# Two-layer transformer trunk: gated delta net, sparse attention, convolved feed-forward

A Trainium2 kernel in Tile, and a series of changes to it. Each change is traced through the code, then its result is given.

Every projection streams weight tiles by DMA, splits each into `hi` and `lo` parts on ScalarE and VectorE, and accumulates their products in `mm` banks of PSUM; `gemm_t_steps` and `gemm_steps` are generators that can be advanced in pieces. The delta-net layer loops over eight groups: `keys`, `values` and `zgate` project, `front` builds decays and Gram products, and `substitute` inverts the diagonal blocks. `finish` then runs `solve` and `outputs` of one group together with `mixes` of the next, advanced through `self.inter` between projection matmuls. Data dependencies and pool slots order the buffers, while `behind` and `after` add edges that place small TensorE work after a chosen projection matmul. In the last group `ahead` starts two blocks of the `gdn_w_o` projection, with `self.loose` set for the first three rounds.

## The inputs

The reference program's inputs, by name, type and shape:

~~~text
x: float32 [1, 256, 2048]
p: float32 [2, 1, 256, 256]
gdn_w_in: float32 [1, 2048, 12352]
gdn_conv_w: float32 [1, 4, 8192]
gdn_a_log: float32 [1, 32]
gdn_dt_bias: float32 [1, 32]
gdn_norm_g: float32 [1, 128]
gdn_w_o: float32 [1, 4096, 2048]
dsa_w_in: float32 [1, 2048, 5264]
dsa_kidx_ln_g: float32 [1, 128]
dsa_kidx_ln_b: float32 [1, 128]
dsa_w_o: float32 [1, 2048, 2048]
rel_bias: float32 [32, 16]
ln1_g: float32 [2, 2048]
ln1_b: float32 [2, 2048]
ffn_w_gate: float32 [2, 2048, 5120]
ffn_w_up: float32 [2, 2048, 5120]
ffn_conv_w: float32 [2, 3, 5120]
ffn_w_down: float32 [2, 5120, 2048]
ln2_g: float32 [2, 2048]
ln2_b: float32 [2, 2048]
ple_w_proj: float32 [2, 256, 2048]
ple_w_gate: float32 [2, 2048, 2048]
~~~

## The kernel

This version passes the check below. Parts that the changes do not touch are left out, as marked.

~~~python
import itertools
import math
from contextlib import ExitStack
import numpy as np
import concourse.bass as bass
from concourse import mybir
F32 = mybir.dt.float32
F32R = mybir.dt.float32r
I32 = mybir.dt.int32
AF = mybir.ActivationFunctionType
ALU = mybir.AluOpType
PSUM = bass.MemoryType.PSUM
DRAM = bass.MemoryType.DRAM
P = 128
S = 256
D = 2048
KT = D // P
D_FF = 5120
ALPHA = 4.0 ** 0.25
LN_EPS = 1e-5
RMS_EPS = 1e-6
BIG = 3.0e38
SENT = -3.4e38
NR = 383
W_AHEAD = 1000
C_IDENT, C_TRI, C_QMIN, C_XINIT, C_ONES, C_REP, C_BLK, C_CMIN, C_CAUSAL = 0, 128, 256, 384, 640, 768, 896, 900, 1028
N_CONST = 1156
def constants():
# ... lines 29 to 47 left out
    return c, (np.arange(32)[:, None] == b[None, :]).astype(np.float32)
def bcast(ap, n, axis):
    dims = [list(x) for x in ap.ap]
    dims.insert(axis, [0, n])
    return bass.AP(tensor=ap.tensor, offset=ap.offset, ap=dims)
class Trunk:
    def __init__(self, nc, tc, ctx, t):
        self.low_last = False
        self.nc, self.tc, self.t = nc, tc, t
        pool = lambda **k: ctx.enter_context(tc.tile_pool(**k))
# ... lines 58 to 66 left out
        self.ident = self.const.tile([P, P], F32, tag="ident", name="ident")
        cst = self.cst = self.cp.tile([P, C_CMIN - P], F32, tag="cst", name="cst")
        self.tri = cst[:, C_TRI - P:C_TRI - P + P]
        self.xinit = cst[:, C_XINIT - P:C_XINIT - P + 256]
        self.ones = cst[:, C_ONES - P:C_ONES - P + P]
        self.rep = cst[:, C_REP - P:C_REP - P + P]
        self.blk = cst[:, C_BLK - P:C_BLK - P + 4]
        self.qmin = cst[:, C_QMIN - P:C_QMIN - P + P]
        self.xT = self.xtp.tile([P, KT, 2, S], F32R, tag="xT", name="xT")
        self.loose = False
        self.first, self.ready, self.inter = (), {}, iter(())
    def after(self, ins, to, sync=False):
        kind = mybir.DependencyClass.Sync if sync else mybir.DependencyClass.NoSync
        self.tc.add_manual_dep(ins.ins, to.ins.name, mybir.DependencyInfo(kind, mybir.DependencyReason.DATA),
                               reason="order")
    def behind(self, ins):
        self.after(ins, self.tail if self.loose else self.recent)
        return ins
    def weights(self, src, rows, nk, *cols, own=None):
        key = (src.tensor.name, src.offset, rows, cols)
        if key in self.ready:
            return self.ready.pop(key)
        nc = self.nc
        shape = [P, nk, sum(n for _, n in cols)]
        raw = self.wp.tile(shape, F32, tag="raw", name="raw")
        o = 0
        for c0, n in cols:
            nc.sync.dma_start(out=raw[:, :, o:o + n],
                              in_=src[rows:rows + nk * P, c0:c0 + n].rearrange("(k p) n -> p k n", p=P))
            o += n
        hi, lo = own or (self.hl.tile(shape, F32R, tag=k, name=k) for k in ("hi", "lo"))
        with self.tc.high_priority(offset=W_AHEAD):
            act = nc.scalar.activation(hi, raw, AF.Copy)
            ins = nc.vector.tensor_tensor(lo, raw, hi.bitcast(F32), op=ALU.subtract)
        if self.first:
            for y, to in zip((act, ins), self.first):
                self.after(y, to)
            self.first = ()
        self.split_by = act, ins
        return hi, lo
    def early(self, *args, own=None):
        src, rows, nk, *cols = args
        self.ready[src.tensor.name, src.offset, rows, tuple(cols)] = self.weights(*args, own=own)
    def gemm_t_steps(self, src, c0, n, x, done, kt=KT):
        nc = self.nc
        for c in range(c0, c0 + n, 256):
            w = min(256, c0 + n - c)
            nt = [(o, min(P, w - o)) for o in range(0, w, P)]
            ps = [self.mm.tile([P, 512], F32, tag="mm", name="mm_ps") for _ in nt]
            nk = 1024 // w
            for k0 in range(0, kt, nk):
                hi, lo = self.weights(src, k0 * P, nk, (c, w))
                turns = ("lo", "hi") if k0 and self.low_last else ("hi", "lo")
                self.low_last = turns[1] == "lo"
                for part in turns:
                    stop = part == turns[1]
                    for k in range(nk):
                        last = stop and k0 + k == kt - 1
                        for (o, m), q in zip(nt, ps):
                            if part == "hi":
                                ins = nc.tensor.matmul(q[:m, :], hi[:, k, o:o + m],
                                                       x[:, k0 + k].rearrange("p a b -> p (a b)"),
                                                       start=k0 + k == 0, stop=last)
                            else:
                                ins = nc.tensor.matmul(q[:m, S:], lo[:, k, o:o + m], x[:, k0 + k, 0, :],
                                                       start=False, stop=last)
                        self.tail = self.recent = ins
                        if k == nk - 1 or (part == "hi" and k % 2):
                            next(self.inter, None)
                if k0 + nk < kt:
                    yield
            for (o, m), q in zip(nt, ps):
                done((c - c0 + o) // P, q[:m, :])
            yield
    def gemm_steps(self, src, c0, n, x, kt, done, also=(), end=1, held=None, pin=False):
        nc = self.nc
        cols = ((c0, n), *also)
        n = sum(m for _, m in cols)
        ps = [self.mm.tile([P, 512], F32, tag="mm", name="b_ps") for _ in range(2)]
        nk = min(1 << (1024 // n).bit_length() - 1, kt)
        starts = list(range(0, kt, nk))
        for group in [[k0] for k0 in starts[:-end]] + [starts[-end:]]:
            last = group[-1] == starts[-1]
            parts = []
            for k0 in group:
                m = min(nk, kt - k0)
                hi, lo = self.weights(src, k0 * P, m, *cols)
                parts += [(k0 + k, hi[:, k, :], lo[:, k, :]) for k in range(m)]
            if last and held is not None:
                held()
            behind = self.last if last and (pin or held is not None) else None
            for halves in ((0,), (1,)) if last else (range(2),):
                for k, hi, lo in parts:
# ... lines 160 to 174 left out
    def parted(self, pool, name, n):
        a = self.big.tile([P, 32, 2, S], F32R, tag="big", name=name + "A")
        b = pool.tile([P, n - 32, 2, S], F32R, tag=name + "B", name=name + "B") if n > 32 else None
        return lambda k: a[:, k] if k < 32 else b[:, k - 32]
    @staticmethod
    def go_(*steps):
        steps = list(steps)
        while steps:
            steps = [g for g in steps if next(g, steps) is not steps]
    def gemm_t(self, *args):
        self.go_(self.gemm_t_steps(*args))
    def gemm(self, *args, **how):
        self.go_(self.gemm_steps(*args, **how))
    def fold(self, pool, out, ps):
        nc = self.nc
        m = ps.shape[0]
        t = pool.tile([P, S], F32, tag="fold", name="fold", bufs=2)
        nc.scalar.activation(t[:m], ps[:, S:], AF.Copy)
        nc.vector.tensor_tensor(out, ps[:, :S], t[:m], op=ALU.add)
    def split(self, hi, lo, src):
        return (self.nc.scalar.activation(hi, src, AF.Copy),
                self.nc.vector.tensor_tensor(lo, src, hi.bitcast(F32), op=ALU.subtract))
    def to_xT(self, xT, x, a, k0, to=None):
        ps = self.sp.tile([P, 4, P], F32, tag="sp", name="t_ps")
        for k in range(4):
            self.turned = self.nc.tensor.transpose(ps[:, k], x[:, k * P:(k + 1) * P], self.ident)
            if to is not None:
                self.after(self.turned, to)
        return self.split(xT[:, k0:k0 + 4, 0, a * P:(a + 1) * P], xT[:, k0:k0 + 4, 1, a * P:(a + 1) * P], ps)
    def rows(self, pool, src, n, tag, bufs=1, start=None):
        r = pool.tile([P, n], F32, tag=tag, name=tag, bufs=bufs)
        ins = self.nc.gpsimd.dma_start(out=r, in_=bass.AP(tensor=src.tensor, offset=src.offset, ap=[[0, P], [1, n]]))
        if start is not None:
            self.after(ins, start, sync=True)
        return r
    def residual(self, xb, ps, st):
        self.nc.vector.scalar_tensor_tensor(xb, xb, ALPHA, ps, op0=ALU.mult, op1=ALU.add)
        self.nc.vector.bn_stats(st, xb)
    def moments(self, pool, st, eps):
        nc = self.nc
        mv = pool.tile([P, 2], F32, tag="mv", name="mv", bufs=4)
        nc.vector.bn_aggr(mv, st)
        nc.vector.tensor_scalar(mv[:, 1:2], mv[:, 1:2], eps, None, op0=ALU.add)
        return mv[:, 0:1], self.rsqrt(pool, mv[:, 1:2], 1)
    def rsqrt(self, pool, z, n):
        nc = self.nc
        y = pool.tile([P, n], F32, tag=f"rs{n}", name=f"rs{n}", bufs=4)
        t = pool.tile([P, n], F32, tag=f"rt{n}", name=f"rt{n}", bufs=2)
# ... lines 223 to 231 left out
    def scale_of(self, pool, st, a):
        nc = self.nc
        mv = pool.tile([P, 2], F32, tag="lmv", name="lmv", bufs=2)
        w = pool.tile([P, 4], F32, tag="lw", name="lw", bufs=2)
# ... lines 236 to 247 left out
    def layer_norm(self, pool, g, b, gb, copies):
        nc, x, xT = self.nc, self.x, self.xT
        (_, r0, nm0), (m1, r1, _) = self.scales
        with self.tc.high_priority():
# ... lines 252 to 255 left out
            for k0 in range(0, KT, 2):
# ... lines 257 to 263 left out
                ps = self.sp.tile([P, 2, S], F32, tag="bk" if k0 % 4 else "sp", name="n_ps")
# ... lines 265 to 269 left out
                xb = pool.tile([P, 2, S], F32, tag="xb", name="xb", bufs=2)
# ... lines 271 to 287 left out
        def affine(pool, nb, start, bufs=1):
            cs = slice(nb * 512, (nb + 1) * 512)
            gr, br = (self.rows(pool, r[cs], 512, k, bufs, start) for r, k in ((g, "lng"), (b, "lnb")))
            def apply(halves=range(2)):
                for a in halves:
                    nc.vector.tensor_tensor(x[:, a, cs], x[:, a, cs], gr, op=ALU.mult)
                    nc.vector.tensor_tensor(x[:, a, cs], x[:, a, cs], br, op=ALU.add)
            return apply
        return affine
    def gdn_gates(self, pool, w, gk):
        nc, t = self.nc, self.t
        ab, dt, al, gr = w[:64, 0:S], w[:, 256:288], w[:, 288:320], w[:64, 320:448]
        def done(n, ps):
            with self.tc.high_priority():
                self.fold(pool, ab, ps)
# ... lines 303 to 305 left out
        ps = self.sp.tile([P, 2, 64], F32, tag="sp", name="ab_ps")
# ... lines 307 to 324 left out
        self.beta = gk.tile([P, 2, 32], F32, tag="beta", name="beta")
# ... lines 326 to 328 left out
        self.gc = gk.tile([P, 2, 32], F32, tag="gc", name="gc")
        self.ngc = gk.tile([P, 2, 32], F32, tag="ngc", name="ngc")
        self.gout = gk.tile([P, 32], F32, tag="go", name="go")
        g64 = g.rearrange("p a h -> p (a h)")
        pc = self.sp.tile([P, 256], F32, tag="sp", name="gc_ps")
# ... lines 334 to 340 left out
        self.grow = self.dr.tile([64, P], F32, tag="grow", name="grow", bufs=1)
        nc.gpsimd.dma_start(out=self.grow, in_=gr)
    def gdn(self, ahead):
        nc, tc, t = self.nc, self.tc, self.t
        oT = self.oT = self.big.tile([P, 32, 2, S], F32R, tag="big", name="oT")
        with tc.tile_pool(name="gk", bufs=1) as gk, tc.tile_pool(name="gw", bufs=1) as pool:
            cw = gk.tile([P, 4, 64], F32, tag="cw", name="cw")
            ng = gk.tile([P, 1], F32, tag="ng", name="ng")
            xs = [pool.tile([P, 4, S], F32, tag=k, name="x_in", bufs=2 if k == "qd" else 1)
                  for k in ("qd", "qd", "zs", "u")]
            w = pool.tile([P, 1024], F32, tag="L", name="gates")
            def load(nb):
                k0 = 4 * nb
                if not nb:
                    src, shape = t["gdn_w_in"], [P, 4, 256]
                    raw = self.wp.tile(shape, F32, tag="raw", name="raw")
                    tiles = [self.hl.tile(shape, F32R, tag=k, name=k) for k in ("hi", "lo")]
# ... lines 358 to 379 left out
    def gdn_groups(self, pool, gk, cw, ng, oT, load, gates, ahead):
        nc, t = self.nc, self.t
        w_in = t["gdn_w_in"]
        pm = pool.tile([P, 2, 4, P], F32, tag="pm", name="pm")
        nc.gpsimd.memset(pm, 0.0)
        LB = pool.tile([P, 2, 6, P], F32, tag="LB", name="LB")
        nc.gpsimd.memset(LB, 0.0)
        pair = lambda c, b: (0, 3, 5)[c] + b - c - 1
        pads = [pool.tile([P, 3 + S], F32, tag=f"pd{i}", name=f"pd{i}") for i in range(2)]
# ... lines 389 to 393 left out
        def conv(n0, out):
            def done(n, ps):
                pd = pads[n % 2]
                self.fold(pool, pd[:, 3:], ps)
                ac = pool.tile([P, S], F32, tag="ac", name="ac", bufs=2)
# ... lines 399 to 403 left out
                block = lambda a: ac[:, a * P:(a + 1) * P].rearrange("p (b i) -> p b i", b=4)
                for o, c in zip(o, (block(0), block(1))) if isinstance(o, list) else ((o, ac),):
                    nc.scalar.activation(o, c, AF.Tanh, scale=0.5)
                    nc.vector.scalar_tensor_tensor(o, o, 1.0, c, op0=ALU.add, op1=ALU.mult)
            return done
        def decays(s):
            g = s["g"]
            dm = s["qd"] = pool.tile([P, 2, 4, P], F32, tag="qd", name="qd", bufs=2)
            nc.sync.dma_start(out=dm, in_=bass.AP(tensor=self.grow.tensor, offset=self.grow.offset + 4 * g * P,
                                                    ap=[[0, P], [32 * P, 2], [1, 4 * P]]))
            L = s["L"] = pool.tile([P, 4, 2, P], F32, tag="L", name="L")
            for a in range(2):
                for h in h4:
                    ins = nc.scalar.activation(L[:, h, a], dm[:, a, h], AF.Relu,
                                               bias=self.ngc[:, a, 4 * g + h:4 * g + h + 1])
                    if g:
                        self.behind(ins)
                nc.scalar.activation(L[:, :, a], L[:, :, a], AF.Exp, scale=-1.0)
        def causal(s):
            g, dm = s["g"], s["qd"]
            do = s["qo"] = pool.tile([P, 4, P], F32, tag="qo", name="qo", bufs=2)
            for h in h4:
                nc.scalar.activation(do[:, h], dm[:, 1, h], AF.Exp, bias=self.gout[:, 4 * g + h:4 * g + h + 1])
            n21 = s["n21"] = pool.tile([P, 4, P], F32, tag="n21", name="n21", bufs=2)
            nc.vector.tensor_tensor(five(n21), bcast(s["gram"][0][:, :, P:S], 2, 2), five(do), op=ALU.mult)
            for a in range(2):
                for h in h4:
                    gc = self.gc[:, a, 4 * g + h:4 * g + h + 1]
                    nc.vector.scalar_tensor_tensor(dm[:, a, h], dm[:, a, h], gc, self.qmin, op0=ALU.subtract, op1=ALU.min)
                nc.scalar.activation(dm[:, a], dm[:, a], AF.Exp)
            gt = s["gt"] = pool.tile([P, 2, 4, P], F32, tag="gt", name="gt")
            for a, ps in enumerate(s["gram"]):
                nc.vector.tensor_tensor(five(gt[:, a]), bcast(ps[:, :, 0:P], 2, 2), five(dm[:, a]), op=ALU.mult)
            lo = s["lo"] = self.dr.tile([32, 2, 4, 6, 32], F32, tag="lb", name="lo")
            for c in range(3):
                nc.sync.dma_start(out=lo.rearrange("k a h n j -> k (a h) (n j)")[:, :, 32 * pair(c, c + 1):][:, :, :96 - 32 * c],
                                  in_=gt[32 * c:32 * c + 32, :, :, 32 * c + 32:].rearrange("k a h i -> k (a h) i"))
            sq = s["sq"] = pool.tile([P, 2, S], F32, tag="y0", name="sq")
            nc.scalar.activation(sq, s["q"], AF.Square)
        def keys(g, rest=()):
            s = {"g": g}
            def out(x):
                def tile(n):
                    if not n:
                        s[x] = pool.tile([P, 2, S], F32, tag=x, name=x)
                    return s[x][:, n]
                return tile
            steps = (self.gemm_t_steps(w_in, 2048 + 256 * g, 256, self.xT, conv(16 + 2 * g, out("k"))),
                     self.gemm_t_steps(w_in, 256 * g, 256, self.xT, conv(2 * g, out("q"))))
            if not g:
                for nb in range(4):
                    load(nb)
# ... lines 456 to 460 left out
                next(gates)
            for i, x in enumerate(steps):
                for j, _ in enumerate(x):
                    if i and rest:
                        rest.pop(0)()
            return s
        def gram(k, y, pin=True):
            p1 = self.sp.tile([P, 2, S], F32, tag="sp", name="g1_ps")
            p2 = self.sp.tile([P, 2, P], F32, tag="sp", name="g2_ps")
            for j in range(2):
                for ins in (nc.tensor.matmul(p1[:, j], k[:, j, 0:P], y[:, j], start=True, stop=True),
                            nc.tensor.matmul(p2[:, j], k[:, j, P:S], y[:, j, P:S], start=True, stop=True)):
                    if pin:
                        self.behind(ins)
            return p1, p2
        def sums(s):
            g = s["g"]
            small = lambda tag, *shape: pool.tile([P, *shape], F32, tag=tag, name=tag, bufs=2)
            ss, ik = small("ss", 4), small("ik", 4)
            s["gram"] = gram(s["k"], s["k"], g > 0)
            for a, ps in enumerate(s["gram"]):
                for h in range(2):
                    d = pool.tile([P, P], F32, tag="sqs", name="dg")
                    nc.vector.scalar_tensor_tensor(d, ps[:, h, 0:P], 1.0, self.ident, op0=ALU.mult, op1=ALU.mult,
                                                   accum_out=ss[:, 2 * h + a:2 * h + a + 1])
            c, x8 = s["c"], s["x8"] = small("c", 2, 2, 2), small("x8", 2, 8)
            nc.vector.tensor_scalar(ss, ss, 4 * RMS_EPS, None, op0=ALU.add)
            rk = self.rsqrt(pool, ss, 4)
            nc.vector.tensor_tensor(ik, rk, rk, op=ALU.mult)
            jar = lambda ap: bcast(ap.rearrange("p (j a) -> p a j", a=2), 2, 3)
            beta = self.beta[:, :, 4 * g:4 * g + 4].rearrange("p a (j r) -> p a j r", r=2)
            nc.vector.tensor_tensor(c, beta, jar(ik), op=ALU.mult)
            flat = lambda ap: ap.rearrange("p a j r -> p (a j r)")
            nc.vector.tensor_scalar(x8[:, 1], flat(c), -1.0, None, op0=ALU.mult)
            sv = x8[:, 0].rearrange("p (a j r) -> p a j r", a=2, j=2)
            nc.vector.tensor_tensor(sv, beta, jar(rk), op=ALU.mult)
            nc.vector.tensor_scalar(x8[:, 0], x8[:, 0], 0.5, None, op0=ALU.mult)
            rd = s["rd"] = self.dr.tile([2, P], F32, tag="rd", name="rd")
            nc.sync.dma_start(out=rd.rearrange("j p -> p j"), in_=rk.rearrange("p (j a) -> p a j", a=2)[:, 1])
        def blocks(s):
            g, c, L = (s[x] for x in ("g", "c", "L"))
            p1, p2 = s["gram"]
            for a, ps in enumerate((p1, p2)):
                for h in h4:
                    nc.vector.scalar_tensor_tensor(L[:, h, a], ps[:, h // 2, 0:P], c[:, a, h // 2, h % 2:h % 2 + 1],
                                                   L[:, h, a], op0=ALU.mult, op1=ALU.mult)
            lt = self.dr.tile([8, 4, 32, 32], F32, tag="lt", name="lt")
# ... lines 508 to 510 left out
            ld = s["ld"] = pool.tile([P, 32, 32], F32, tag="ld", name="ld")
            for e in h4:
                nc.sync.dma_start(out=ld[32 * e:32 * e + 32], in_=bass.AP(tensor=lt.tensor, offset=lt.offset,
                                                                          ap=[[1024, 32], [1, 1024]]))
        def mixes(s):
            q, k, dm = (s[x] for x in ("q", "k", "qd"))
            pss = self.sp.tile([P, 4], F32, tag="sp", name="ss_ps")
            for h in range(2):
                for a in range(2):
                    self.behind(nc.tensor.matmul(pss[:, 2 * h + a:][:, 0:1], s["sq"][:, h, a * P:(a + 1) * P],
                                                 self.ones[:, 0:1], start=True, stop=True))
            xm = pool.tile([P, 4, 16], F32, tag="xm", name="xm")
            nc.vector.tensor_tensor(xm, bcast(s["x8"].rearrange("p q e -> p (q e)"), 4, 1), bcast(self.blk, 16, 2),
                                    op=ALU.mult)
            ps8 = self.sp.tile([P, 16, 4], F32, tag="sp", name="s8_ps")
            self.behind(nc.tensor.matmul(ps8.rearrange("p e h -> p (e h)"), self.rep, xm.rearrange("p b e -> p (b e)"),
                                         start=True, stop=True))
            xh = pool.tile([P, 16, 4], F32, tag="xm", name="xh")
            nc.vector.tensor_tensor(xh, ps8, bcast(self.blk, 16, 1), op=ALU.mult)
            s8 = s["s8"] = pool.tile([P, 4, 2, 2], F32, tag="s8", name="s8", bufs=2)
            nc.vector.tensor_reduce(s8.rearrange("p b q a -> p (b q a)"), xh, axis=mybir.AxisListType.X, op=ALU.add)
            wq = s["wq"] = pool.tile([P, 2, 2], F32, tag="wq", name="wq", bufs=2)
            nc.vector.tensor_scalar(wq.rearrange("p h a -> p (h a)"), pss, 4 * RMS_EPS, RMS_EPS * 128.0,
                                    op0=ALU.add, op1=ALU.mult)
            yield from pause(4)
            p1, p2 = gram(k, q)
            for a, ps in enumerate((p1, p2)):
                nc.vector.tensor_tensor(five(dm[:, a]), bcast(ps[:, :, 0:P], 2, 2), five(dm[:, a]), op=ALU.mult)
            nc.vector.tensor_tensor(five(s["qo"]), bcast(p1[:, :, P:S], 2, 2), five(s["qo"]), op=ALU.mult)
            rr = pool.tile([P, 2, P], F32, tag="y0", name="rr")
            nc.sync.dma_start(out=rr, in_=bass.AP(tensor=s["rd"].tensor, offset=s["rd"].offset,
                                                  ap=[[0, P], [P, 2], [1, P]]))
            nc.vector.tensor_tensor(five(s["n21"]), bcast(rr, 2, 2), five(s["n21"]), op=ALU.mult)
        def substitute(s):
            ld = s["ld"]
            xi = pool.tile([P, 8, 32], F32, tag="xi", name="xi")
            tmp = pool.tile([P, 8, 32], F32, tag="xt", name="xt")
            nc.gpsimd.tensor_copy(xi, self.xinit.rearrange("p (c j) -> p c j", c=8))
            for i in range(31):
                w, m = 31 - i, i // 4 + 1
                nc.gpsimd.tensor_tensor(tmp[:, :m, :w], bcast(ld[:, i + 1:, i], m, 1),
                                        xi[:, :m, i:i + 1].to_broadcast([P, m, w]), op=ALU.mult)
                nc.gpsimd.tensor_tensor(xi[:, :m, i + 1:], xi[:, :m, i + 1:], tmp[:, :m, :w], op=ALU.subtract)
            tt = s["tt"] = self.dr.tile([8, 4, 8, 4, 32], F32, tag="tt", name="tt")
            for e in range(4):
                nc.gpsimd.dma_start(out=tt[:, :, :, e].rearrange("q b c j -> (q b) c j"), in_=xi[32 * e:32 * e + 32])
        def inverses(s):
            for h in h4:
                nc.gpsimd.dma_start(out=pm[32 * h:32 * h + 32, :, :, 32 * h:32 * h + 32].rearrange("p a b j -> p (a b) j"),
                                    in_=s["tt"][2 * h:2 * h + 2].rearrange("a b c e j -> (c e) (a b) j"))
            for h in h4:
                for a in range(2):
                    nc.sync.dma_start(out=LB[32 * h:32 * h + 32, a, :, 32 * h:32 * h + 32], in_=s["lo"][:, a, h])
        def values(s):
            g = s["g"]
            v = [pool.tile([P, 4, 4, 32], F32, tag=f"v{a}", name="v", bufs=1 + a) for a in range(2)]
            steps = self.gemm_t_steps(w_in, 4096 + 512 * g, 512, self.xT,
                                      conv(32 + 4 * g, lambda n: [x[:, :, n] for x in v]))
            if not g:
                next(steps)
                next(gates, None)
# ... lines 572 to 576 left out
            def turn(a):
                vs = pool.tile([P, 4, P], F32, tag="vs", name="vs")
                ps = self.sp.tile([P, 4, P], F32, tag="bk" if a else "sp", name="v_ps")
                for b in range(4):
                    self.behind(nc.tensor.transpose(ps[:, b], v[a][:, b].rearrange("p h i -> p (h i)"), self.ident))
                for b in range(4):
                    nc.scalar.activation(vs[:, b], ps[:, b], AF.Identity, scale=s["s8"][:, b, 0, a:a + 1])
                s["vs"] = vs
            s["v1"], s["turn"] = v[1], turn
            return [lambda: turn(0)]
        def zgate(s, rest):
            zs = s["zs"] = pool.tile([P, 2, 512], F32, tag="zs", name="zs")
            def done(a, ps):
                nc.scalar.activation(zs[:, a], ps, AF.Tanh, scale=0.5)
                nc.vector.scalar_tensor_tensor(zs[:, a], zs[:, a], 1.0, ps, op0=ALU.add, op1=ALU.mult)
            for j, _ in enumerate(self.gemm_steps(w_in, 8192 + 512 * s["g"], 512, lambda k: self.xT[:, k], KT, done)):
                if j and rest:
                    rest.pop(0)()
        def solve(s):
            u = s["u"] = pool.tile([P, 2, 4, P], F32, tag="u", name="u")
            bank = lambda name: self.sp.tile([P, P], F32, tag="bk", name=name)
            for a in range(2):
                if a:
                    ps = self.sp.tile([P, 4, 4, 32], F32, tag="bk", name="x_ps")
                    for h in h4:
                        self.behind(nc.tensor.matmul(ps[:, :, h], u[:, 0, h],
                                                     s["n21"][:, h].rearrange("p (b i) -> p b i", b=4),
                                                     start=True, stop=True))
                    with self.tc.high_priority():
                        nc.vector.scalar_tensor_tensor(s["v1"], ps, -2.0, s["v1"], op0=ALU.mult, op1=ALU.add)
                    yield from pause(2)
                    s["turn"](1)
                    yield from pause(2)
                y = pool.tile([P, 4, P], F32, tag="y", name="ys", bufs=2)
                for b in range(4):
                    r = s["vs"][:, b]
                    if b:
                        ps = bank("l_ps")
                        for c in range(b):
                            self.behind(nc.tensor.matmul(ps, LB[:, a, pair(c, b)], y[:, c], start=not c, stop=c == b - 1))
                        r = pool.tile([P, P], F32, tag="ts", name="ts")
                        with self.tc.high_priority():
                            nc.vector.scalar_tensor_tensor(r, ps, s["s8"][:, b, 1, a:a + 1], s["vs"][:, b],
                                                           op0=ALU.mult, op1=ALU.add)
                        yield from pause(2)
                    ps = bank("y_ps")
                    self.behind(nc.tensor.matmul(ps, pm[:, a, b], r, start=True, stop=True))
                    with self.tc.high_priority():
                        if b < 3:
                            nc.scalar.activation(y[:, b], ps, AF.Copy)
                        for h in h4:
                            nc.scalar.activation(u[32 * b:32 * b + 32, a, h], ps[32 * h:32 * h + 32], AF.Copy)
                    yield from pause(2)
                yield
        def outputs(s):
            g, u = s["g"], s["u"]
            ss = pool.tile([P, 2, 2, 2], F32, tag="oss", name="oss", bufs=2)
            f = pool.tile([P, 2, 2, 2], F32, tag="of", name="of", bufs=2)
            parts = []
            for a in range(2):
                ps = self.sp.tile([P, 4, P], F32, tag="bk", name="o_ps")
                for h in h4:
                    if a:
                        self.behind(nc.tensor.matmul(ps[:, h], s["qo"][:, h], u[:, 0, h], start=True, stop=False))
                    self.behind(nc.tensor.matmul(ps[:, h], s["qd"][:, a, h], u[:, a, h], start=not a, stop=True))
                sq = pool.tile([P, P], F32, tag="sqs", name="sqs")
                for h in h4:
                    nc.scalar.activation(sq, ps[:, h], AF.Square, accum_out=ss[:, a, h // 2, h % 2:h % 2 + 1])
                nc.vector.scalar_tensor_tensor(f[:, a], ss[:, a], 1.0 / 128, bcast(s["wq"][:, :, a], 2, 2),
                                               op0=ALU.mult, op1=ALU.add)
                parts.append(ps)
                yield from pause(2)
            fa = self.rsqrt(pool, f.rearrange("p a j r -> p (a j r)"), 8)
            def gate(a):
                ot = pool.tile([P, 4, P], F32, tag="y", name="ot", bufs=2)
                for h in h4:
                    ins = nc.vector.scalar_tensor_tensor(ot[:, h], parts[a][:, h], fa[:, 4 * a + h:4 * a + h + 1],
                                                         s["zs"][:, a, h * P:(h + 1) * P], op0=ALU.mult, op1=ALU.mult)
                def turn():
                    ps = self.sp.tile([P, 4, P], F32, tag="bk", name="ot_ps")
                    for h in h4:
                        t = self.behind(nc.tensor.transpose(ps[:, h], ot[:, h], self.ident))
                        if not h:
                            self.after(t, ins, sync=True)
                    hi = oT[:, 4 * g:4 * g + 4, 0, a * P:(a + 1) * P]
                    lo = oT[:, 4 * g:4 * g + 4, 1, a * P:(a + 1) * P]
                    nc.scalar.activation(hi, ps, AF.Identity, scale=ng)
                    nc.vector.scalar_tensor_tensor(lo, ps, ng, hi.bitcast(F32), op0=ALU.mult, op1=ALU.subtract)
                return turn
            rest.extend([gate(a) for a in range(2)])
        def finish(s, n):
            steps = [itertools.chain(pause(0 if s["g"] else 4), solve(s), outputs(s))]
            if n is not None:
                steps.append(itertools.chain(pause(20), mixes(n)))
            while steps:
                yield
                steps = [x for x in steps if next(x, steps) is not steps]
        def front(s):
            with self.tc.high_priority() if not s["g"] else ExitStack():
                decays(s)
                sums(s)
                blocks(s)
            causal(s)
        def flush():
            for _ in self.inter:
                pass
        rest, s = [], keys(0)
        for g in range(8):
            turn = values(s)
            if g < 7:
                if not g:
                    zgate(s, [])
                    self.inter = itertools.chain(pause(3), mixes(s))
                n = keys(g + 1)
                flush()
                rest.extend(turn)
                zgate(n, rest)
            else:
                self.loose = True
                ahead(3, ())
                flush()
                self.loose = False
                rest.extend(turn)
                ahead(3, rest)
            inverses(s)
# ... lines 702 to 712 left out
    BLOCKS = ((0, 512), (512, 512), (1024, 512), (1536, 512))
    def project_steps(self, src, h, kt, i, **how):
        c, n = self.BLOCKS[i]
        def done(a, ps):
            self.residual(self.x[:, a, c:c + n], ps, self.st[:, a, i])
            if how:
                self.scales.append(self.scale_of(self.norm, self.st, a))
        return self.gemm_steps(src, c, n, h, kt, done, **how)
    def project(self, pool, src, h, kt, g, b, cols, prepare, lead, side=1, begun=None):
        nc, blocks = self.nc, self.BLOCKS
        self.st = pool.tile([P, 2, len(blocks), 6], F32, tag="st", name="st")
# ... lines 724 to 726 left out
        gb = pool.tile([P, 2 * KT], F32, tag="gb", name="gb")
# ... lines 728 to 732 left out
        def held():
            for x in lead:
                self.early(*x)
# ... lines 736 to 745 left out
    def ffn(self, i, affine):
        nc, tc, t = self.nc, self.tc, self.t
        with tc.tile_pool(name="hp", bufs=1) as hp, tc.tile_pool(name="fp", bufs=1) as pool:
            NF = D_FF // P
# ... lines 750 to 752 left out
            pads = [pool.tile([P, 2 + S], F32, tag=f"fpd{i}", name=f"fpd{i}") for i in range(2)]
            for pd in pads:
                nc.gpsimd.memset(pd[:, 0:2], 0.0)
            def gate(n, ps):
                pd = pads[n % 2]
                self.fold(pool, pd[:, 2:], ps)
                ac = gates[n] = pool.tile([P, S], F32, tag="fac", name="fac", bufs=3)
                nc.scalar.activation(ac, pd[:, 2:], AF.Identity, scale=cw[:, 2, n:n + 1])
                for k in (1, 0):
                    nc.vector.scalar_tensor_tensor(ac, pd[:, k:k + S], cw[:, k, n:n + 1], ac,
                                                   op0=ALU.mult, op1=ALU.add)
                self.mark = nc.scalar.activation(ac, ac, AF.Silu)
            def up(n, ps):
                h = pool.tile([P, S], F32, tag="fh", name="fh", bufs=2)
                self.fold(pool, h, ps)
                nc.vector.tensor_tensor(h, h, gates[n], op=ALU.mult)
                self.split(hT(n)[:, 0], hT(n)[:, 1], h)
            distances = self.distances(pool) if not i else iter(())
            for n in range(0, NF, 2):
                steps = (self.gemm_t_steps(t["ffn_w_gate"][i], n * P, 256, self.xT, lambda m, ps: gate(n + m, ps)),
# ... lines 773 to 784 left out
    def lead(self, i):
        return [(self.t[k][i], 0, 4, (0, 256)) for k in ("ffn_w_gate", "ffn_w_up")]
    def prepare(self, i, pool):
        nc, t = self.nc, self.t
        cw = self.fcw = pool.tile([P, 3, D_FF // P], F32, tag="fcw", name="fcw")
        nc.gpsimd.dma_start(out=cw, in_=t["fconv_t"][i])
        pw = self.pw = pool.tile([P, 2, D], F32, tag="pw", name="pw")
        pt = pw[:, 0, D - 512:].rearrange("p (k t) -> p k t", k=2)
        nc.gpsimd.dma_start(out=pt, in_=t["p_t"][i])
        pT = pool.tile([P, 2, 2, S], F32R, tag="pT", name="pT")
        self.split(pT[:, :, 0], pT[:, :, 1], pt)
        left = [0, 1, 2, 3]
        def fetch():
            for j in range(2):
                own = [self.xT[:, k:k + 2].rearrange("p k a s -> p k (a s)") for k in (8 + 4 * j, 10 + 4 * j)]
                self.early(t["ple_w_proj"][i], 0, 2, (left[j] * 512, 512), own=own)
        def fill():
            ins = []
            for _ in range(2):
                nb = left.pop(0)
                self.gemm(t["ple_w_proj"][i], nb * 512, 512, lambda k: pT[:, k], 2, lambda a, ps: ins.append(
                    nc.scalar.activation(pw[:, a, nb * 512:(nb + 1) * 512], ps, AF.Copy)), pin=True)
            return ins
        self.fill = fetch, fill
        return self.fill
    def ple(self, i, affine, xT=None, out=None):
        nc, tc, t, x = self.nc, self.tc, self.t, self.x
        rest = []
        def turn():
            if rest:
                rest.pop(0)()
        with tc.tile_pool(name="pp", bufs=1) as pool:
            def done(nb):
                cs = slice(nb * 512, (nb + 1) * 512)
                def f(a, ps):
                    s = pool.tile([P, 512], F32, tag="sg", name="sg", bufs=2)
                    nc.scalar.activation(s, ps, AF.Sigmoid)
                    nc.vector.tensor_tensor(s, s, self.pw[:, a, cs], op=ALU.mult)
                    nc.vector.tensor_tensor(x[:, a, cs], x[:, a, cs], s, op=ALU.add)
                    if out is not None:
                        nc.sync.dma_start(out=out[0, a * P:(a + 1) * P, cs], in_=x[:, a, cs])
                    if xT is not None:
                        rest.append(lambda: self.to_xT(xT, x[:, a, cs], a, nb * 4))
                return f
# ... lines 829 to 854 left out
    def distances(self, pool):
        nc, t = self.nc, self.t
        rb = pool.tile([32, 16], F32, tag="rb", name="rb")
        nc.gpsimd.dma_start(out=rb, in_=t["rel_bias"])
        oh = pool.tile([32, NR], F32, tag="xb", name="oh", bufs=2)
        nc.gpsimd.dma_start(out=oh, in_=t["onehot"])
        yield
        ps = self.sp.tile([16, NR], F32, tag="sp", name="f_ps")
        nc.tensor.matmul(ps, rb, oh, start=True, stop=True)
        fs = pool.tile([16, NR], F32, tag="xb", name="fs", bufs=2)
        nc.vector.tensor_copy(fs, ps)
        fd = self.dr.tile([16, NR], F32, tag="fd", name="fd", bufs=1)
        nc.gpsimd.dma_start(out=fd, in_=fs)
        R = 16 * NR
        fx = self.fx = self.dr.tile([P, R + 1], F32, tag="fx", name="fx", bufs=1)
# ... lines 870 to 874 left out
    def dsa(self, pool, xT, oT, rest):
# ... lines 876 to 879 left out
        masks = pool.tile([P, 2, P], F32, tag="masks", name="masks")
        nc.gpsimd.dma_start(out=masks, in_=t["cst"][:, C_CMIN:].rearrange("p (m j) -> p m j", m=2))
        wi = pool.tile([P, 2, 16], F32, tag="wi", name="wi")
        kiT = pool.tile([P, S], F32, tag="kiT", name="kiT")
        ki = pool.tile([P, 2, P + 16], F32, tag="ki", name="ki")
        v = pool.tile([P, 2, 512], F32, tag="vv", name="vv")
        NI, NV = P + 16, 184
        def keys_values(a, ps):
            nc.scalar.activation(ki[:, a], ps[:, :NI], AF.Copy)
            nc.scalar.activation(v[:, a, :NV], ps[:, NI:], AF.Copy)
        def keys():
            mv = pool.tile([P, 2, 2], F32, tag="kmv", name="kmv")
            z = pool.tile([P, 2], F32, tag="kz", name="kz")
            for a in range(2):
                st = pool.tile([P, 6], F32, tag="kst", name="kst", bufs=2)
# ... lines 895 to 903 left out
        def turn():
            pt = self.sp.tile([P, 2, P], F32, tag="sp", name="ki_ps")
            for a in range(2):
                nc.tensor.transpose(pt[:, a], ki[:, a, :P], self.ident)
            nc.vector.tensor_copy(kiT, pt.rearrange("p a s -> p (a s)"))
        sc = [pool.tile([P, span[a]], F32, tag=f"sc{a}", name=f"sc{a}") for a in range(2)]
        first, due = [], []
        def spaced(steps):
            for j, _ in enumerate(steps):
                for x in due:
                    x[0] -= 1
                while due and due[0][0] < 0:
                    due.pop(0)[1]()
        def at_once():
            while due:
                due.pop(0)[1]()
        def index(h, ps):
            qi = pool.tile([P, S], F32, tag="qi", name="qi", bufs=2)
            self.fold(pool, qi, ps)
            if h > 1:
                due.append([2, lambda: score(h, qi)])
            else:
                first.append(qi)
        def score(h, qi):
            p2 = self.sp.tile([P, 3 * P], F32, tag="sp", name="sc_ps")
# ... lines 929 to 932 left out
            rl = pool.tile([P, 3 * P], F32, tag="rl", name="rl", bufs=2)
# ... lines 934 to 947 left out
        bias = [pool.tile([P, 16, span[a]], F32, tag=f"bias{a}", name=f"bias{a}") for a in range(2)]
        def scores(n, ps):
            index(n + 2, ps)
            if n < 8:
                a, h = n // 4, n % 4 * 4
                ins = nc.gpsimd.dma_start(out=bias[a][:, h:h + 4],
                                          in_=bass.AP(tensor=fx.tensor, offset=fx.offset + 255 - P * a + NR * h,
                                                      ap=[[R, P], [NR, 4], [1, span[a]]]))
                self.after(ins, self.mark, sync=True)
# ... lines 957 to 967 left out
        for a in range(2):
            dg = sc[a][:, span[a] - P:]
            nc.vector.tensor_tensor(dg, dg, masks[:, 0], op=ALU.min)
            for i in range(8):
                m8 = pool.tile([P, 8], F32, tag="m8", name="m8", bufs=2)
# ... lines 973 to 979 left out
        kT = pool.tile([P, 4, S], F32, tag="kT", name="kT")
        self.gemm_t(w_in, 2048, 512, xT, lambda n, ps: self.fold(pool, kT[:, n], ps))
        def attend(h, ps):
            j = h // 4
            q = pool.tile([P, S], F32, tag="qq", name="qq", bufs=2)
            self.fold(pool, q, ps)
            lg = self.sp.tile([P, 3 * P], F32, tag="sp", name="lg_ps")
            pr = pool.tile([P, 3 * P], F32, tag="pr", name="pr", bufs=2)
            sl = (slice(0, P), slice(P, 3 * P))
            sm = pool.tile([P, 4], F32, tag="sm", name="sm", bufs=2)
# ... lines 990 to 999 left out
            pT = pool.tile([P, 3, P], F32, tag="prT", name="prT", bufs=2)
            def turn():
                tp = self.sp.tile([P, 3, P], F32, tag="bk", name="tp_ps")
                for m in range(3):
                    self.after(nc.tensor.transpose(tp[:, m], pr[:, m * P:(m + 1) * P], self.ident), self.tail)
                nc.scalar.activation(pT, tp, AF.Copy)
            def mix():
                po = self.sp.tile([P, S], F32, tag="bk", name="po_ps")
                vs = [v[:, a, j * P:(j + 1) * P] for a in range(2)]
                self.after(nc.tensor.matmul(po[:, 0:P], vs[0], pT[:, 0], start=True, stop=True), self.tail)
                nc.tensor.matmul(po[:, P:], vs[0], pT[:, 1], start=True, stop=False)
                nc.tensor.matmul(po[:, P:], vs[1], pT[:, 2], start=False, stop=True)
                self.split(oT[:, h, 0], oT[:, h, 1], po)
# ... lines 1013 to 1017 left out
    def run(self, out):
        nc, tc, t = self.nc, self.tc, self.t
        begun = [self.project_steps(t["gdn_w_o"], lambda k: self.oT[:, k], 32, i) for i in range(2)]
        def ahead(n, rest):
            for j in range(n):
                for g in begun:
                    next(g)
                    if j and rest:
                        rest.pop(0)()
        self.gdn(ahead)
        xp = tc.alloc_tile_pool(name="xp", bufs=1, side="right")
        x = self.x = xp.tile([P, 2, D], F32, tag="x", name="x")
        nc.sync.dma_start(out=x, in_=t["x"].rearrange("(a q) d -> q a d", q=P))
        pp = tc.alloc_tile_pool(name="pw0", bufs=1, side="right")
        with tc.tile_pool(name="l1", bufs=1) as pool:
# ... lines 1033 to 1035 left out
        big = self.big.tile([P, 32, 2, S], F32R, tag="big", name="xT2")
# ... lines 1037 to 1039 left out
        with tc.tile_pool(name="da", bufs=1) as pool:
            self.dsa(pool, xT, aT, rest)
        pp = tc.alloc_tile_pool(name="pw1", bufs=1, side="right")
        with tc.tile_pool(name="l1", bufs=1) as pool:
# ... lines 1044 to 1049 left out
_SQUEEZE = ("x", "gdn_w_in", "gdn_conv_w", "gdn_a_log", "gdn_dt_bias", "gdn_norm_g", "gdn_w_o",
            "dsa_w_in", "dsa_kidx_ln_g", "dsa_kidx_ln_b", "dsa_w_o")
_KEEP = ("p", "rel_bias", "ln1_g", "ln1_b", "ln2_g", "ln2_b", "ffn_w_gate", "ffn_w_up", "ffn_conv_w",
         "ffn_w_down", "ple_w_proj", "ple_w_gate")
def kernel(**inputs):
# ... lines 1055 to 1072 left out
    for n, a in host.items():
        arrays[f"in_{n}"] = a
        t[n] = nc.dram_tensor(f"in_{n}", a.shape, mybir.dt.from_np(a.dtype), kind="ExternalInput").ap()
    out = nc.dram_tensor("out_0", (1, S, D), F32, kind="ExternalOutput").ap()
# ... lines 1077 to 1081 left out
~~~

## The check

Each version is built for the chip and then run in the instruction-level simulator with its race detector on. The run must end, and the outputs must be finite and agree with the reference within bounds. A version can fail by a data race (a PSUM bank conflict among them), a semaphore race, a deadlock, NaN or inf, wrong values, a read of memory that it has not written, or a refusal by the build. The simulator fills memory that was never written with NaN and refuses most reads of bytes that still belong to an earlier tile. Tile gives a tile its slot at its first write; tiles of one tag take their slots in the order in which the code first writes them, while other ready work may be reordered; a deadlock over slots is found when the kernel is built.

## Change 1, to the kernel above

~~~diff
--- before.py
+++ after.py
@@ -73,14 +73,13 @@
         self.blk = cst[:, C_BLK - P:C_BLK - P + 4]
         self.qmin = cst[:, C_QMIN - P:C_QMIN - P + P]
         self.xT = self.xtp.tile([P, KT, 2, S], F32R, tag="xT", name="xT")
-        self.loose = False
         self.first, self.ready, self.inter = (), {}, iter(())
     def after(self, ins, to, sync=False):
         kind = mybir.DependencyClass.Sync if sync else mybir.DependencyClass.NoSync
         self.tc.add_manual_dep(ins.ins, to.ins.name, mybir.DependencyInfo(kind, mybir.DependencyReason.DATA),
                                reason="order")
     def behind(self, ins):
-        self.after(ins, self.tail if self.loose else self.recent)
+        self.after(ins, self.recent)
         return ins
     def weights(self, src, rows, nk, *cols, own=None):
         key = (src.tensor.name, src.offset, rows, cols)
@@ -692,10 +691,8 @@
                 rest.extend(turn)
                 zgate(n, rest)
             else:
-                self.loose = True
                 ahead(3, ())
                 flush()
-                self.loose = False
                 rest.extend(turn)
                 ahead(3, rest)
             inverses(s)
~~~

The change removes the flag `self.loose` with its three assignments, and `behind` always orders an instruction after `self.recent`. Two things are to be checked: whether no remaining line of the kernel reads `self.loose`, and whether the edges that `behind` adds during the last group's `ahead(3, ())` and `flush()` form no cycle with the `gdn_w_o` matmuls that `self.recent` then names.

The printed code names `self.loose` in three assignments and in one read, inside `behind`. The diff deletes the assignments and rewrites that read as `self.after(ins, self.recent)`, so no printed line looks the attribute up.

In the last group, `ahead(3, ())` steps block 0 and then block 1 of `begun` in each round. `outputs` of group 6 ends the `finish` chain, 38 pauses in, and group 7's `values` advances that chain only 24 times. Its `o_ps` matmuls therefore stand behind a block 1 matmul.

Block 1 wants `mm` banks. The Trainium skill's "PSUM — Partial Sum Buffer" gives eight; two `sp` (`g1_ps`, `g2_ps`) and two `bk` (`parts`) leave four. Block 0 keeps two open until its 32 k tiles are summed. Group 7's `zgate` keeps two until `done` writes `zs`. Pool `gw` has one `zs` slot, kept by group 6 until `gate(a)` reads it together with `o_ps`. So `o_ps` waits for block 1, block 1 for `zgate`, `zgate` for `zs`, and `zs` for `o_ps`: a deadlock.

Verdict: it deadlocks.

Result: the version deadlocked.

~~~text
DeadlockException: Deadlock detected!
Tile zs_7155 (needed by I-7320, InstActivation from kernel.py::589) is waiting for a slot of tag 'zs' (without tag= or offset=, a tile's tag is its name) of pool 'gw' (bufs=1); all of that tag's slots are held by zs_6167.
Tile b_ps_7870 (needed by I-7878, InstMatmult from kernel.py::161) is waiting for a slot of tag 'mm' of pool 'mm' (bufs=4); all of that tag's slots are held by b_ps_7156, b_ps_7157, b_ps_7826, b_ps_7827.
Tile hi_8035 (needed by I-8037, InstActivation from kernel.py::98) is waiting for a slot of tag 'hi' (without tag= or offset=, a tile's tag is its name) of pool 'hl' (bufs=3); all of that tag's slots are held by hi_7874, hi_7929, hi_7993.
[cut]
~~~

## Change 2, to the kernel above

~~~diff
--- before.py
+++ after.py
@@ -73,14 +73,14 @@
         self.blk = cst[:, C_BLK - P:C_BLK - P + 4]
         self.qmin = cst[:, C_QMIN - P:C_QMIN - P + P]
         self.xT = self.xtp.tile([P, KT, 2, S], F32R, tag="xT", name="xT")
-        self.loose = False
+        self.six = False
         self.first, self.ready, self.inter = (), {}, iter(())
     def after(self, ins, to, sync=False):
         kind = mybir.DependencyClass.Sync if sync else mybir.DependencyClass.NoSync
         self.tc.add_manual_dep(ins.ins, to.ins.name, mybir.DependencyInfo(kind, mybir.DependencyReason.DATA),
                                reason="order")
     def behind(self, ins):
-        self.after(ins, self.tail if self.loose else self.recent)
+        self.after(ins, self.tail if self.six else self.recent)
         return ins
     def weights(self, src, rows, nk, *cols, own=None):
         key = (src.tensor.name, src.offset, rows, cols)
@@ -470,14 +470,14 @@
             for j in range(2):
                 for ins in (nc.tensor.matmul(p1[:, j], k[:, j, 0:P], y[:, j], start=True, stop=True),
                             nc.tensor.matmul(p2[:, j], k[:, j, P:S], y[:, j, P:S], start=True, stop=True)):
-                    if pin:
-                        self.behind(ins)
+                    if y is not k:
+                        self.after(ins, self.tail)
             return p1, p2
         def sums(s):
             g = s["g"]
             small = lambda tag, *shape: pool.tile([P, *shape], F32, tag=tag, name=tag, bufs=2)
             ss, ik = small("ss", 4), small("ik", 4)
-            s["gram"] = gram(s["k"], s["k"], g > 0)
+            s["gram"] = gram(s["k"], s["k"])
             for a, ps in enumerate(s["gram"]):
                 for h in range(2):
                     d = pool.tile([P, P], F32, tag="sqs", name="dg")
@@ -692,10 +692,10 @@
                 rest.extend(turn)
                 zgate(n, rest)
             else:
-                self.loose = True
+                self.six = True
                 ahead(3, ())
                 flush()
-                self.loose = False
+                self.six = False
                 rest.extend(turn)
                 ahead(3, rest)
             inverses(s)
~~~

The change renames `self.loose` to `self.six`, leaves the `gram` matmuls of `sums` without an order edge, and orders those of `mixes` after `self.tail`. Two things are to be checked: whether the unpinned `g1_ps` and `g2_ps` of `sums` can take `sp` slots early without blocking work their readers need, and whether the `gram` matmuls of `mixes` can follow `self.tail` with `ss_ps` and `s8_ps` written before them.

`sums` calls `gram(s["k"], s["k"])`, so `y is not k` is false and its four matmuls carry no edge. `g1_ps` and `g2_ps` still take `sp` slots in written order, so dropping the edge adds no wait. Their readers are the `accum_out` products in `sums`, the `L` product in `blocks`, and `n21` and `gt` in `causal`. These use the constant `self.ident` and `c`, `L`, `qo` and `qd`, made from `beta`, `rk`, the gate tiles `self.gc`, `self.ngc` and `self.gout`, `self.qmin` and the decay DMA; no later `sp` tile feeds them, so both slots come free.

In `mixes`, `ss_ps` and `s8_ps` precede the `gram` tiles. `wq` and `xh` read them, fed by `sq`, `x8`, `self.rep` and `self.blk`, none of which needs `gram(k, q)`; both slots are released.

`gemm_t_steps` runs `self.tail = self.recent = ins` before each `next(self.inter, None)`, and `keys` ends in those steps before `flush()`. There `self.tail` is the matmul `behind` would name. In the last group `self.six` is set, so `behind` chooses `self.tail` too. The edge of `mixes` is unchanged, and no circle arises.

Verdict: it passes the check.

Result: the version passed the check.

## Change 3, to the kernel above

~~~diff
--- before.py
+++ after.py
@@ -655,7 +655,7 @@
                 def turn():
                     ps = self.sp.tile([P, 4, P], F32, tag="bk", name="ot_ps")
                     for h in h4:
-                        t = self.behind(nc.tensor.transpose(ps[:, h], ot[:, h], self.ident))
+                        t = nc.tensor.transpose(ps[:, h], ot[:, h], self.ident)
                         if not h:
                             self.after(t, ins, sync=True)
                     hi = oT[:, 4 * g:4 * g + 4, 0, a * P:(a + 1) * P]
@@ -667,7 +667,7 @@
         def finish(s, n):
             steps = [itertools.chain(pause(0 if s["g"] else 4), solve(s), outputs(s))]
             if n is not None:
-                steps.append(itertools.chain(pause(20), mixes(n)))
+                steps.append(itertools.chain(pause(24), mixes(n)))
             while steps:
                 yield
                 steps = [x for x in steps if next(x, steps) is not steps]
@@ -692,10 +692,8 @@
                 rest.extend(turn)
                 zgate(n, rest)
             else:
-                self.loose = True
                 ahead(3, ())
                 flush()
-                self.loose = False
                 rest.extend(turn)
                 ahead(3, rest)
             inverses(s)
~~~

The change drops `behind` from the `ot_ps` transposes in `outputs`, delays `mixes(n)` in `finish` to `pause(24)`, and no longer sets `self.loose`. Two things are to be checked: whether the `ot_ps` transposes can take `bk` slots in written order without a cycle, and whether no matmul that `self.recent` names during `ahead(3, ())` and `flush()` depends on an instruction placed behind it.

Each `ot_ps` transpose reads `ot`, which `gate(a)` has already written, and `self.after(t, ins, sync=True)` holds the first one for the last of those writes. Tiles of tag `bk` are first written in code order, so without `behind` the transposes still take slots in turn and add no edge to any projection.

`self.loose` now stays `False`, so `behind` always uses `self.recent`. `values` of group 7 advances `self.inter` 24 times against 38 pauses in `solve` and `outputs`, so group 6's `o_ps` matmuls land behind a block 1 matmul of `ahead(3, ())`. `pause(24)` moves only `mixes`, which is outside the circle.

Block 1 needs `mm` banks: eight exist (Trainium skill, "PSUM — Partial Sum Buffer"), and two `sp` for `g1_ps` and `g2_ps` plus two `bk` for `parts` leave four. Unfinished block 0 holds two, group 7's `zgate` two. `zgate`'s `done` needs the only `zs` slot, which group 6 holds until `gate(a)` reads `zs` with `o_ps`. `o_ps` waits for block 1: deadlock.

Verdict: it deadlocks.

Result: the version deadlocked.

~~~text
DeadlockException: Deadlock detected!
Tile zs_7155 (needed by I-7320, InstActivation from kernel.py::590) is waiting for a slot of tag 'zs' (without tag= or offset=, a tile's tag is its name) of pool 'gw' (bufs=1); all of that tag's slots are held by zs_6167.
Tile b_ps_7858 (needed by I-7866, InstMatmult from kernel.py::162) is waiting for a slot of tag 'mm' of pool 'mm' (bufs=4); all of that tag's slots are held by b_ps_7156, b_ps_7157, b_ps_7811, b_ps_7812.
Tile hi_8035 (needed by I-8037, InstActivation from kernel.py::99) is waiting for a slot of tag 'hi' (without tag= or offset=, a tile's tag is its name) of pool 'hl' (bufs=3); all of that tag's slots are held by hi_7862, hi_7929, hi_7993.
[cut]
~~~

## Change 4, on top of change 2

~~~diff
--- before.py
+++ after.py
@@ -470,14 +470,14 @@
             for j in range(2):
                 for ins in (nc.tensor.matmul(p1[:, j], k[:, j, 0:P], y[:, j], start=True, stop=True),
                             nc.tensor.matmul(p2[:, j], k[:, j, P:S], y[:, j, P:S], start=True, stop=True)):
-                    if y is not k:
-                        self.after(ins, self.tail)
+                    if pin:
+                        self.behind(ins)
             return p1, p2
         def sums(s):
             g = s["g"]
             small = lambda tag, *shape: pool.tile([P, *shape], F32, tag=tag, name=tag, bufs=2)
             ss, ik = small("ss", 4), small("ik", 4)
-            s["gram"] = gram(s["k"], s["k"])
+            s["gram"] = gram(s["k"], s["k"], g > 0)
             for a, ps in enumerate(s["gram"]):
                 for h in range(2):
                     d = pool.tile([P, P], F32, tag="sqs", name="dg")
@@ -514,11 +514,16 @@
                                                                           ap=[[1024, 32], [1, 1024]]))
         def mixes(s):
             q, k, dm = (s[x] for x in ("q", "k", "qd"))
+            p1, p2 = gram(k, q)
+            for a, ps in enumerate((p1, p2)):
+                nc.vector.tensor_tensor(five(dm[:, a]), bcast(ps[:, :, 0:P], 2, 2), five(dm[:, a]), op=ALU.mult)
+            nc.vector.tensor_tensor(five(s["qo"]), bcast(p1[:, :, P:S], 2, 2), five(s["qo"]), op=ALU.mult)
+            yield from pause(5)
             pss = self.sp.tile([P, 4], F32, tag="sp", name="ss_ps")
             for h in range(2):
                 for a in range(2):
-                    self.behind(nc.tensor.matmul(pss[:, 2 * h + a:][:, 0:1], s["sq"][:, h, a * P:(a + 1) * P],
-                                                 self.ones[:, 0:1], start=True, stop=True))
+                    self.after(nc.tensor.matmul(pss[:, 2 * h + a:][:, 0:1], s["sq"][:, h, a * P:(a + 1) * P],
+                                                self.ones[:, 0:1], start=True, stop=True), self.tail)
             xm = pool.tile([P, 4, 16], F32, tag="xm", name="xm")
             nc.vector.tensor_tensor(xm, bcast(s["x8"].rearrange("p q e -> p (q e)"), 4, 1), bcast(self.blk, 16, 2),
                                     op=ALU.mult)
~~~

The change restores `pin` and `behind` in `gram`, inserts a `gram(k, q)` with its multiplies and `pause(5)` at the head of `mixes`, and orders the `ss_ps` matmuls after `self.tail`. Two things are to be checked: whether `s["qd"]` and `s["qo"]` are each multiplied by that product exactly once before `outputs` reads them, and whether the `sp` tiles of `mixes` get slots in written order.

The new head of `mixes` computes `gram(k, q)` and multiplies `dm[:, a]`, which is `s["qd"]`, by `ps[:, :, 0:P]` for both `a`, and `s["qo"]` by `p1[:, :, P:S]`, all in place. The diff leaves the later lines of `mixes` alone. After `yield from pause(4)` they run `p1, p2 = gram(k, q)` again and apply the same three in-place products.

`causal` left a decay E in `qd` and `qo`. With G the raw product of `k` and `q`, the first pass gives E·G and the second E·G·G. `outputs` uses both tiles as matmul operands, `s["qd"][:, a, h]` and `s["qo"][:, h]`. The factors `fa` scale whole rows and cannot undo an element-wise extra G.

The `sp` tiles of `mixes` are now first written as `g1_ps`, `g2_ps`, `ss_ps`, `s8_ps`, `g1_ps`, `g2_ps`. Each is read by VectorE work whose other inputs are constants or come from `causal`, `sums` or an earlier tile of the list, so slots pass on in order. The build and the ordering hold, but the attention weights are wrong in every group.

Verdict: it gives wrong values.

Result: the version gave wrong values.

~~~text
output 0 (1, 256, 2048): relative error 3.893e-01 (under 2e-2 is asked for); farthest at (0, 0, 628): -1.7604942321777344 for 3.1024630069732666
~~~
